# Two-layer mLSTM, convolution and retention mixer with adaptive layer norms and FFN

A Trainium2 kernel in Tile, and a series of changes to it. Each change is traced through the code, then its result is given.

The kernel runs two layers over 384 tokens, each made of a mixer with mLSTM, convolution and retention paths followed by a gated FFN. Most weights arrive by DMA in `wraw` tiles, are split into `F32R` high and low parts, and are multiplied on the tensor engine into one-bank `ps` tiles. Python generators (`threads`) and the lists `fillers` and `dvq` are advanced by `tick`, which fixes where their instructions stand in code order. Most modulation vectors are built by `ada_steps`, which collects sums in `mrows` and delivers them to `modT` in SBUF and `gdr` in DRAM. Tile orders readers behind writers that come earlier in code order, and each tag's `bufs` slots pass from tile to tile as the last access of the older one ends.

## The inputs

The reference program's inputs, by name, type and shape:

~~~text
x_prompt: float32 [1, 128, 1024]
x_sample: float32 [1, 256, 1024]
state_mlstm_C: float32 [1, 2, 2, 4, 128, 128]
state_mlstm_n: float32 [1, 2, 2, 4, 128]
state_mlstm_m: float32 [1, 2, 2, 4]
state_ret_S: float32 [1, 2, 2, 4, 128, 128]
c: float32 [1, 1024]
c_ctx: float32 [1024]
ada_w: float32 [2, 1024, 6144]
ada_b: float32 [2, 6144]
in_w: float32 [2, 1024, 8208]
mlstm_gate_b: float32 [2, 4, 4]
mlstm_norm_w: float32 [2, 512]
mlstm_out_w: float32 [2, 512, 1024]
conv_w: float32 [2, 31, 512]
conv_b: float32 [2, 512]
conv_ln_w: float32 [2, 512]
conv_ln_b: float32 [2, 512]
conv_out_w: float32 [2, 512, 1024]
ret_decay: float32 [2, 2, 4]
ret_norm_w: float32 [2, 512]
ret_out_w: float32 [2, 512, 1024]
out_w: float32 [2, 1024, 1024]
ln1_w: float32 [2, 1024]
ln1_b: float32 [2, 1024]
ln2_w: float32 [2, 1024]
ln2_b: float32 [2, 1024]
ffn_w13: float32 [2, 1024, 5632]
ffn_w2: float32 [2, 2816, 1024]
~~~

## The kernel

This version passes the check below. Parts that the changes do not touch are left out, as marked.

~~~python
from contextlib import ExitStack
import numpy as np
import concourse.bass as bass
import concourse.tile as tile
from concourse import mybir
from concourse._compat import with_exitstack
F32 = mybir.dt.float32
F32R = mybir.dt.float32r
AF = mybir.ActivationFunctionType
ALU = mybir.AluOpType
P = 128
D = 1024
KT = 8
T = 384
NT = 3
DEPTH = 2
NH = 4
W = 512
FF = 2816
KF = FF // P
CK = 31
PAD = 15
CW = 399
UW = 429
ALPHA = (2.0 * DEPTH) ** 0.25
KSC = 128.0 ** -0.5
EPS = 1e-5
BIG = 3.0e38
M6 = 11
WRAW = 3
WADA = 1
TAPS1, TAPS2 = 2.6, 3.2
FILL = 0.3
LEADN = 4
AORD = {(0, 0): ((1, 1, 0, 16),), (0, 1): ((0, 1),), (0, 4): ((1, 2, 0, 16),), (0, 5): ((0, 2),),
        (1, 3): ((1, 3, 0, 16),), (1, 5): ((0, 3),)}
URG = 200
AFF = 5
WHI = 5
WLO = 4
NB = {512: 3, 429: 4, T: 6, 256: 4, P: 4}
O_MQ, O_MK, O_MV, O_MO, O_MG = 0, 512, 1024, 1536, 2048
O_CA, O_CG = 2064, 2576
O_RQ, O_RK, O_RV, O_RG, O_GM = 3088, 3600, 4112, 4624, 5136
C_ID, C_SELM, C_UO = 0, 128, 130
C_OL, C_MF, C_MB, C_J = C_UO + 128, C_UO + 384, C_UO + 512, C_UO + 768
C_SEL = C_J + 4
C_DIST = C_SEL + 8
C_COS = C_DIST + T
C_SIN = C_COS + 256
C_S16 = C_SIN + 256
C_W = C_S16 + 16
def const_array():
# ... lines 54 to 83 left out
    for c in range(16):
        a[c, C_S16 + c] = 1
        a[16 + c, C_S16 + c] = 1
    return a
@with_exitstack
def tile_kernel(ctx: ExitStack, tc: tile.TileContext, a: dict, o: list):
    nc = tc.nc
    mm = nc.tensor.matmul
    tr = nc.tensor.transpose
    act = nc.scalar.activation
    tt = nc.vector.tensor_tensor
    ts_ = nc.vector.tensor_scalar
    stt = nc.vector.scalar_tensor_tensor
    y_prompt, y_sample, new_C, new_n, new_m, new_S = o
    ctx.enter_context(nc.allow_non_contiguous_dma(reason="small vectors and strided weight columns"))
    cst = ctx.enter_context(tc.tile_pool(name="cst", bufs=1))
    wp = ctx.enter_context(tc.tile_pool(name="wp", bufs=1))
    big = ctx.enter_context(tc.tile_pool(name="big", bufs=1))
    sm = ctx.enter_context(tc.tile_pool(name="sm", bufs=1))
    pp = ctx.enter_context(tc.tile_pool(name="pp", bufs=8, space=bass.MemoryType.PSUM))
    dr = ctx.enter_context(tc.tile_pool(name="dr", bufs=1, space=bass.MemoryType.DRAM))
    def psum(name="ps"):
        return pp.tile([P, 512], F32, tag="ps", name=name)
    def m6(shape=(P, 4, T), dt=F32, name="m6"):
        return big.tile(list(shape), dt, tag="m6", name=name, bufs=M6)
    def tmp(shape, tag, bufs=2, dt=F32):
        n = 1
        for v in shape[1:]:
            n *= v
        if n in NB and bufs != 1:
            return sm.tile(list(shape), dt, tag=f"w{n}", name=tag, bufs=NB[n])
        return sm.tile(list(shape), dt, tag=tag, name=tag, bufs=bufs)
    threads = []
    fillers = []
    dvq = []
    rate = {"fill": 0.0, "acc": 0.0, "taps": 0.0, "tacc": 0.0}
    def urgent():
        return tc.high_priority(offset=URG)
    def spawn(gen, delay=0):
        th = [delay, gen]
        threads.append(th)
        return th
    def step(th):
        try:
            th[0] = next(th[1]) or 0
        except StopIteration:
            threads.remove(th)
    def finish(th):
        while th in threads:
            step(th)
    def fill(n=1):
        for _ in range(min(n, len(fillers))):
            fillers.pop(0)()
    def taps(n):
        for _ in range(min(n, len(dvq))):
            dvq.pop(0)()
    def tick(w=1.0):
        for th in list(threads):
            if th[0] > 0:
                th[0] -= 1
            else:
                step(th)
        rate["acc"] += w * rate["fill"]
        while rate["acc"] >= 1.0:
            rate["acc"] -= 1.0
            fill()
        rate["tacc"] += w * rate["taps"]
        n = int(rate["tacc"])
        rate["tacc"] -= n
        taps(n)
    craw = cst.tile([P, 2, KT], F32, tag="craw", name="craw")
    nc.sync.dma_start(craw[:, 0, :], a["c_ctx"].rearrange("(k p) -> p k", p=P))
    nc.sync.dma_start(craw[:, 1, :], a["c"].rearrange("o (k p) -> p (o k)", p=P))
    cc = cst.tile([P, C_W], F32, tag="cc", name="cc")
    nc.sync.dma_start(cc[:, 0:C_UO], a["consts"][:, 0:C_UO])
    ident = cc[:, C_ID:C_ID + P]
    selm = cc[:, C_SELM:C_SELM + 2]
    UO = cc[:, C_UO:C_UO + P]
    OL = cc[:, C_OL:C_OL + 256]
    MF = cc[:, C_MF:C_MF + 256]
    MB = cc[:, C_MB:C_MB + 256]
    jcol = [cc[:, C_J + i:C_J + i + 1] for i in range(4)]
    dist = cc[:, C_DIST:C_DIST + T]
    cosE = cc[:, C_COS:C_COS + 256]
    sinE = cc[:, C_SIN:C_SIN + 256]
    sel16 = cc[0:32, C_S16:C_S16 + 16]
    x = [cst.tile([P, D], F32, tag=f"x{t}", name=f"x{t}") for t in range(NT)]
    cs = cst.tile([P, KT, 32], F32, tag="cs", name="cs")
    nc.vector.memset(cs, 0.0)
    for m in range(2):
        act(cs[:, :, m], craw[:, m, :], AF.Silu)
    half = cst.tile([P, 4], F32, tag="half", name="half")
    nc.gpsimd.memset(half, -0.5)
    def split(hi, lo, src):
        nc.scalar.copy(hi, src)
        tt(lo, src, hi.bitcast(F32), op=ALU.subtract)
    def wraw(src, nk=4):
        raw = wp.tile([P, 4, 512], F32, tag="wraw", name="wraw", bufs=WRAW)[:, 0:nk, :]
        nc.sync.dma_start(raw, src.rearrange("(k p) f -> p k f", p=P))
        return raw
    def whl(shape, *srcs):
        hi = wp.tile(shape, F32R, tag="whi", name="whi", bufs=WHI)
        lo = wp.tile(shape, F32R, tag="wlo", name="wlo", bufs=WLO)
        k = 0
        for src in srcs:
            n = src.shape[1]
            split(hi[:, k:k + n, :], lo[:, k:k + n, :], src)
            k += n
        return hi, lo
    def wrows(src, nk):
        out = []
        for k0 in range(0, nk, 4):
            n = min(4, nk - k0)
            raw = wraw(src[k0 * P:(k0 + n) * P, :], n)
            for k in range(0, n, 2):
                hi, lo = whl([P, 2, 512], raw[:, k:k + 2, :])
                out += [(hi[:, i, :], lo[:, i, :]) for i in range(2)]
        return out
    def wcols(src, nk, ncols):
        cw = 1024 // nk
        for c0 in range(0, ncols, 512):
            n = min(512, ncols - c0)
            raws = []
            for k in range(0, nk, 4):
                raw = wp.tile([P, 4, n], F32, tag="wraw", name="wraw", bufs=WRAW)
                nc.sync.dma_start(raw, src[k * P:(k + 4) * P, c0:c0 + n].rearrange("(k p) f -> p k f", p=P))
                raws.append(raw)
            for q0 in range(0, n, 2 * cw):
                parts = [whl([P, nk, cw], *[r[:, :, q:q + cw] for r in raws]) for q in range(q0, min(n, q0 + 2 * cw), cw)]
                for hi, lo in parts:
                    for j in range(0, cw, P):
                        yield [(hi[:, k, j:j + P], lo[:, k, j:j + P]) for k in range(nk)]
    def accum(out, pairs, first=True, last=True):
        n = len(pairs)
        for i, ((sh, sl), (vh, vl)) in enumerate(pairs):
            mm(out, sh, vh, start=(first and i == 0), stop=False)
            mm(out, sh, vl, start=False, stop=False)
            mm(out, sl, vh, start=False, stop=(last and i == n - 1))
    class Act:
        def __init__(self, nk, name):
            self.t = [(m6(dt=F32R, name=name + "h"), m6(dt=F32R, name=name + "l")) for _ in range((nk + 3) // 4)]
        def part(self, k, s=slice(0, T)):
            h, l_ = self.t[k // 4]
            return h[:, k % 4, s], l_[:, k % 4, s]
        def put(self, k, src):
            split(*self.part(k), src)
        def put4(self, q, t, src):
            s = slice(t * P, (t + 1) * P)
            h, l_ = self.t[q]
            split(h[:, :, s], l_[:, :, s], src)
    def colsA(src, ncols, ha, nk, evac, first=0):
        for j, w in enumerate(wcols(src, nk, ncols)):
            ps = psum()
            accum(ps[:, 0:T], [(w[k], ha.part(k)) for k in range(nk)])
            evac(ps[:, 0:T], first + j)
            tick(nk / KT)
    def tokB(ha, w, t, mid=None):
        ps = psum()
        s = slice(t * P, (t + 1) * P)
        pairs = [(ha.part(k, s), w[k]) for k in range(len(w))]
        if mid is None:
            accum(ps, pairs)
        else:
            n = len(w) * LEADN // 8
            accum(ps, pairs[:n], True, False)
            mid()
            accum(ps, pairs[n:], False, True)
        return ps
    def make_hT(ha, t, S, B):
        m = 0 if t == 0 else 1
        for q in range(2):
            ps = psum()
            for j in range(4):
                f = 4 * q + j
                tr(ps[:, j * P:(j + 1) * P], x[t][:, f * P:(f + 1) * P], ident)
            with urgent():
                hf = tmp((P, 4, P), "hf")
                for j in range(4):
                    f = 4 * q + j
                    act(hf[:, j, :], ps[:, j * P:(j + 1) * P], AF.Identity,
                        bias=B[:, f, m:m + 1], scale=S[:, f, m:m + 1])
                h, l_ = ha.t[q]
                s = slice(t * P, (t + 1) * P)
                nc.vector.tensor_copy(h[:, :, s], hf)
                tt(l_[:, :, s], hf, h[:, :, s].bitcast(F32), op=ALU.subtract)
    def rstd(out, var, shape):
        ve = tmp(shape, "rs_ve")
        ts_(ve, var, EPS, None, op0=ALU.add)
        nc.gpsimd.tensor_tensor(out, ve, half[:, 0:shape[1]], op=ALU.pow)
    def log_sigmoid(out, src, n):
        ab = tmp(n, "ls_ab", 1)
# ... lines 275 to 277 left out
        mn = tmp(n, "ls_mn", 1)
        ts_(mn, src, 0.0, None, op0=ALU.min)
        d = tmp(n, "ls_d", 1)
        ts_(d, e, 2.0, None, op0=ALU.add)
        r = tmp(n, "ls_r", 1)
        nc.vector.reciprocal(r, d)
        s = tmp(n, "ls_s", 1)
        tt(s, e, r, op=ALU.mult)
        s2 = tmp(n, "ls_s2", 1)
        tt(s2, s, s, op=ALU.mult)
        p = tmp(n, "ls_p0", 1)
        ts_(p, s2, 1.0 / 17.0, None, op0=ALU.mult)
        for i in range(7, 0, -1):
            q = tmp(n, f"ls_p{i % 2}", 1)
            stt(q, p, 1.0 / (2 * i + 1), s2, op0=ALU.add, op1=ALU.mult)
            p = q
        q = tmp(n, "ls_q", 1)
        stt(q, p, 1.0, s, op0=ALU.add, op1=ALU.mult)
        stt(out, q, -2.0, mn, op0=ALU.mult, op1=ALU.add)
    modT = [cst.tile([P, 3, 16, 2], F32, tag=f"modT{l}", name=f"modT{l}") for l in range(DEPTH)]
    gdr = [[[dr.tile([1, D], F32, tag=f"g{l}{s}{m}", name=f"g{l}{s}{m}") for m in range(2)] for s in range(2)]
           for l in range(DEPTH)]
    def mrows():
        rows = sm.tile([P, 512], F32, tag="mrows", name="mrows", bufs=1)
        nc.gpsimd.memset(rows, 0.0)
        return rows
    def ada_steps(l, b):
        st = {}
        def one(k):
            def go():
                if k == 0:
                    st["ps"] = psum("adaps")
                    rows = st["rows"] = mrows()
                    for m in range(2):
                        nc.sync.dma_start(rows[m::32],
                                          a["ada_b"][l, b * 2048:(b + 1) * 2048].rearrange("(g n) -> g n", n=512))
                wt = wp.tile([P, 2048], F32, tag="wada", name="wada", bufs=WADA)
                nc.sync.dma_start(wt, a["ada_w"][l, k * P:(k + 1) * P, b * 2048:(b + 1) * 2048])
                for g in range(4):
                    mm(st["ps"][32 * g:32 * g + 32, :], cs[:, k, :], wt[:, 512 * g:512 * g + 512],
                       start=(k == 0), stop=(k == KT - 1))
                if k == KT - 1:
                    rows = st["rows"]
                    tt(rows, st["ps"], rows, op=ALU.add)
                    if b > 0:
                        g0 = 0 if b == 1 else 2
                        for m in range(2):
                            for g in range(2):
                                r = 32 * (g0 + g) + m
                                nc.gpsimd.dma_start(gdr[l][b - 1][m][0:1, g * 512:(g + 1) * 512], rows[r:r + 1, :])
            return go
        def fin():
            ps = psum()
            for q in range(4):
                tr(ps[:, q * P:(q + 1) * P], st["rows"][:, q * P:(q + 1) * P], ident)
            nc.vector.tensor_copy(
                modT[l][:, b, :, :].rearrange("p (g q) m -> p q g m", q=4),
                ps.rearrange("p (q g r) -> p q g r", q=4, r=32)[:, :, :, 0:2])
        return [one(k) for k in range(KT)] + [fin]
    def mod_affine(shift, scale, w, b):
        S = tmp((P, KT, 2), "modS")
        ts_(S, scale, 1.0, None, op0=ALU.add)
        B = tmp((P, KT, 2), "modB")
        for m in range(2):
            tt(B[:, :, m], S[:, :, m], b, op=ALU.mult)
            tt(B[:, :, m], B[:, :, m], shift[:, :, m], op=ALU.add)
            tt(S[:, :, m], S[:, :, m], w, op=ALU.mult)
        return S, B
    def ln_consts(l, s):
        srcs = [gdr[l][s][m][0:1, :] for m in range(2)] + [a[f"ln{s + 1}_{nm}"][l:l + 1, :] for nm in ("w", "b")]
        tiles = [m6((P, 3, 512), name="lnc") for _ in range(3)]
        got = []
        for i in range(8):
            g = tiles[i // 3][:, i % 3, :]
            hf = i % 2
            nc.sync.dma_start(g, srcs[i // 2][:, hf * 512:(hf + 1) * 512].to_broadcast([P, 512]))
            got.append(g)
        return {(k, hf): got[2 * k + hf] for k in range(4) for hf in range(2)}
    bns = {}
    def resid(t, hf, ps, lc, first, stats):
        s = slice(hf * 512, (hf + 1) * 512)
        g = tmp((P, 512), "gmix")
        tt(g, ps, lc[0 if t == 0 else 1, hf], op=ALU.mult)
        if first:
            stt(x[t][:, s], x[t][:, s], ALPHA, g, op0=ALU.mult, op1=ALU.add)
        else:
            tt(x[t][:, s], x[t][:, s], g, op=ALU.add)
        if stats:
            if hf == 0:
                bns[t] = tmp((P, 2, 6), f"bn{t}", 1)
            nc.vector.bn_stats(bns[t][:, hf, :], x[t][:, s])
    def norm(t, lc=None):
        mv = tmp((P, 2), "mv")
        nc.vector.bn_aggr(mv, bns.pop(t))
        rs = tmp((P, 1), "rs")
        rstd(rs, mv[:, 1:2], (P, 1))
        for hf in range(2):
            v = x[t][:, hf * 512:(hf + 1) * 512]
            if lc is None:
                ts_(v, v, mv[:, 0:1], rs, op0=ALU.subtract, op1=ALU.mult)
            else:
                stt(v, v, mv[:, 0:1], lc[2, hf], op0=ALU.subtract, op1=ALU.mult)
                stt(v, v, rs, lc[3, hf], op0=ALU.mult, op1=ALU.add)
    def affines(lc):
        for t in range(NT):
            for hf in range(2):
                v = x[t][:, hf * 512:(hf + 1) * 512]
                tc.keep_in_program_order(tt(v, v, lc[2, hf], op=ALU.mult))
                tt(v, v, lc[3, hf], op=ALU.add)
                yield 0
    def proj(src, w, lc, first, final=False, after=None):
        nk = w.shape[0] // P
        late = []
        for hf in range(2):
            wl = wrows(w[:, hf * 512:(hf + 1) * 512], nk)
            for t in range(NT):
                ps = tokB(src, wl, t)
                if final and hf == 1:
                    with urgent():
                        resid(t, hf, ps, lc, first, final)
                        norm(t, lc if after is None else None)
                else:
                    resid(t, hf, ps, lc, first, final)
                if final and hf == 1:
                    if after is None:
                        put_out(t)
                    else:
                        late.append(t)
                        if len(late) > 1:
                            after(late.pop(0))
                tick()
        return lambda: [after(t) for t in late]
    def put_out(t):
        for hf in range(2):
            s = slice(hf * 512, (hf + 1) * 512)
            if t == 0:
                nc.sync.dma_start(y_prompt[0, :, s], x[0][:, s])
            else:
                nc.sync.dma_start(y_sample[0, (t - 1) * P:t * P, s], x[t][:, s])
    def pv(l, v, n):
        return pvec[:, l, v:v + n]
    def put_v(dst, e):
        return lambda ps, t: nc.scalar.copy(dst[:, t, :, 0:e], ps.rearrange("p (h e) -> p h e", e=e))
    def alloc_v():
        v1 = sm.tile([P, NT, NH, 129], F32, tag="v1", name="v1", bufs=1)
        nc.gpsimd.memset(v1[:, :, :, 128:129], 1.0)
        return v1
    def mixing(l, ha, v1, rv):
        inw = a["in_w"][l]
        C0 = sm.tile([P, 2, NH, 129], F32, tag="st", name="C0", bufs=1)
# ... lines 428 to 441 left out
        R = tmp((P, T), "R", 1)
        RM = tmp((P, T), "RM", 1, F32R)
# ... lines 444 to 446 left out
        def gates(ps):
            GG = m6((P, NT, 3, P), name="GG")
# ... lines 449 to 455 left out
            with urgent():
                nc.vector.tensor_copy(natG, pt[:, 0:48].rearrange("p (t c) -> p t c", c=16))
                gv = natG.rearrange("p t (d g h) -> p t d g h", d=2, g=2)
                X = tmp((P, NT, 2, NH), "X", 1)
# ... lines 460 to 497 left out
        def scores(kT, qT, h):
            b1, b2 = psum("sc1"), psum("sc2")
            mm(b1[:, 0:P], kT[:, h, 0:P], qT[:, h, 0:P], start=True, stop=True)
            mm(b1[:, P:T], kT[:, h, P:256], qT[:, h, P:T], start=True, stop=True)
            mm(b2[:, 0:256], kT[:, h, 256:T], qT[:, h, P:T], start=True, stop=True)
            return b1, b2
        def knat(kT):
            ps = psum()
            for h in range(NH):
                tr(ps[:, h * P:(h + 1) * P], kT[:, h, 0:P], ident)
            kn = sm.tile([P, NH, P], F32, tag="kn", name="kn", bufs=1)
            nc.scalar.copy(kn, ps.rearrange("p (h e) -> p h e", e=P))
            return kn
        def headnorm(src, dst, h):
            mvv = tmp((P, NT, 2), "hmv")
            for t in range(NT):
                bn = tmp((P, 6), "hbn")
                nc.vector.bn_stats(bn, src[t])
                nc.vector.bn_aggr(mvv[:, t, :], bn)
            rs = tmp((P, NT), "hrs")
            rstd(rs, mvv[:, :, 1], (P, NT))
            nb = tmp((P, NT), "hnb")
            stt(nb, mvv[:, :, 0], -1.0, rs, op0=ALU.mult, op1=ALU.mult)
            for t in range(NT):
                act(dst[:, t, h, :], src[t], AF.Identity, bias=nb[:, t:t + 1], scale=rs[:, t:t + 1])
# ... lines 523 to 596 left out
        def rheads():
            hcN = m6((P, NT, NH, P), name="hcN")
            hc.append(hcN)
            S0 = sm.tile([P, 2, NH, P], F32, tag="st", name="S0", bufs=1)
# ... lines 601 to 612 left out
            for h in range(NH):
# ... lines 614 to 656 left out
                headnorm([ob[:, t * P:(t + 1) * P] for t in range(NT)], hcN, h)
        def roped(dst, sc):
            def go(ps, j):
                xs = tmp((P, T), "ropex")
                act(xs[:, P:T], ps[:, P:T], AF.Copy, scale=sc)
                act(dst[:, j, 0:P], ps[:, 0:P], AF.Copy, scale=sc)
                sh = tmp((P, 256), "ropes")
                nc.vector.stream_shuffle(sh, xs[:, P:T], [i ^ 1 for i in range(32)])
                tt(sh, sh, sinE, op=ALU.mult)
                tt(dst[:, j, P:T], xs[:, P:T], cosE, op=ALU.mult)
                tt(dst[:, j, P:T], dst[:, j, P:T], sh, op=ALU.add)
            return go
        def put_sig(ps, j):
            act(xc[:, j, :], ps, AF.Sigmoid)
        def put_u(ps, j):
            s_ = xc[:, j, :]
            u = tmp((P, UW), "u")
            nc.gpsimd.memset(u, 0.0)
            tt(u[:, PAD:PAD + P], ps[:, 0:P], s_[:, 0:P], op=ALU.mult)
            tt(u[:, 2 * PAD + P:2 * PAD + T], ps[:, P:T], s_[:, P:T], op=ALU.mult)
            st = {}
            def tap(k):
                def go():
                    wk = cwt[:, l, 4 * k + j:4 * k + j + 1]
                    if k == 0:
                        st["a"] = tmp((P, UW), "cacc")
                        ts_(st["a"][:, 0:CW], u[:, 0:CW], wk, pv(l, V_CB + j, 1), op0=ALU.mult, op1=ALU.add)
                    elif k < CK - 1:
                        ac = st["a"][:, 0:CW]
                        tc.keep_in_program_order(stt(ac, u[:, k:k + CW], wk, ac, op0=ALU.mult, op1=ALU.add))
                    else:
                        for o0, o1, n in ((0, 0, P), (P, P + PAD, 256)):
                            stt(xc[:, j, o0:o0 + n], u[:, k + o1:k + o1 + n], wk, st["a"][:, o1:o1 + n],
                                op0=ALU.mult, op1=ALU.add)
                return go
            dvq.extend(tap(k) for k in range(CK))
        def put_mo(ps, j):
            act(moT[:, j, :], ps, AF.Sigmoid)
        def put_rg(ps, j):
            s_ = tmp((P, T), "sig")
            act(s_, ps, AF.Sigmoid)
            tt(rgT[:, j, :], ps, s_, op=ALU.mult)
        def gated(src, gT, vec, A_):
            for h in range(NH):
                ps = psum()
                for t in range(NT):
                    tr(ps[:, t * P:(t + 1) * P], src[:, t, h, :], ident)
                f = tmp((P, T), "gf")
                stt(f, ps[:, 0:T], pv(l, vec + h, 1), gT[:, h, :], op0=ALU.mult, op1=ALU.mult)
                A_.put(h, f)
                yield 0
        wg = tmp((P, KT, 16), "wg")
        nc.sync.dma_start(wg, inw[:, O_MG:O_MG + 16].rearrange("(k p) f -> p k f", p=P))
        wgr = tmp((P, KT, 32), "wgr", 2, F32R)
        split(wgr[:, :, 0:16], wgr[:, :, 16:32], wg)
        ps = psum()
        for k in range(KT):
            for i in range(2):
                mm(ps[0:32, 0:T], wgr[:, k, :], ha.part(k)[i], start=(k == 0 and i == 0), stop=(k == KT - 1 and i == 1))
        thG = spawn(gates(ps[0:32, 0:T]))
        tick()
        mqT, mkT = m6(name="mqT"), m6(name="mkT")
        colsA(inw[:, O_MQ:O_MQ + W], W, ha, KT, lambda p_, j: nc.scalar.copy(mqT[:, j, :], p_))
        colsA(inw[:, O_MK:O_MK + W], W, ha, KT, lambda p_, j: act(mkT[:, j, :], p_, AF.Copy, scale=KSC))
        finish(thG)
        haN = m6((P, NT, NH, P), name="haN")
        hc, got = [], []
        def heads():
            yield from mheads()
            while not got:
                yield 0
            yield from rheads()
        thH = spawn(heads())
        xc = m6((P, NH, T), name="xc")
        rate["taps"] = TAPS1
        colsA(inw[:, O_CG:O_CG + W], W, ha, KT, put_sig)
        colsA(inw[:, O_CA:O_CA + W], W, ha, KT, put_u)
        rqT, rkT = m6(name="rqT"), m6(name="rkT")
        colsA(inw[:, O_RK:O_RK + W], W, ha, KT, roped(rkT, KSC))
        put_q = roped(rqT, 1.0)
        def put_q0(ps, j):
            put_q(ps, j)
            got.append(j)
        colsA(inw[:, O_RQ:O_RQ + W], W, ha, KT, put_q0)
        moT = m6(name="moT")
        colsA(inw[:, O_MO:O_MO + W], W, ha, KT, put_mo)
        hA = Act(4, "hA")
        thA = spawn(gated(haN, moT, V_MN, hA))
        rgT = m6(name="rgT")
        colsA(inw[:, O_RG:O_RG + W], W, ha, KT, put_rg)
        finish(thA)
        finish(thH)
        rate["taps"] = TAPS2
        hC = Act(4, "hC")
        thC = spawn(gated(hc[0], rgT, V_RN, hC))
        mg = [m6(name="mg0"), m6(name="mg1")]
        def branch(br, ow, src, first, ready):
            for c0 in range(0, D, 512):
                g0 = O_GM + br * D + c0
                sg = []
                def put_g(p_, j):
                    s_ = tmp((P, T), "sig")
                    act(s_, p_, AF.Sigmoid)
                    sg.append(s_)
                def put_y(p_, j):
                    f = c0 // P + j
                    dst = mg[f // 4][:, f % 4, :]
                    if first:
                        tt(dst, p_, sg[j], op=ALU.mult)
                    else:
                        tt(sg[j], p_, sg[j], op=ALU.mult)
                        tt(dst, dst, sg[j], op=ALU.add)
                colsA(inw[:, g0:g0 + 512], 512, ha, KT, put_g)
                ready()
                colsA(a[ow][l][:, c0:c0 + 512], 512, src, 4, put_y)
        def conv_norm():
            taps(1000)
            xn = m6((P, NT, 512), name="xn")
            for t in range(NT):
                ps = psum()
                for j in range(NH):
                    tr(ps[:, j * P:(j + 1) * P], xc[:, j, t * P:(t + 1) * P], ident)
                bn = tmp((P, 6), "hbn")
                nc.vector.bn_stats(bn, ps)
                mv = tmp((P, 2), "mv")
                nc.vector.bn_aggr(mv, bn)
                rs = tmp((P, 1), "rs")
                rstd(rs, mv[:, 1:2], (P, 1))
                ts_(xn[:, t, :], ps, mv[:, 0:1], rs, op0=ALU.subtract, op1=ALU.mult)
            yield 1
            for j in range(NH):
                ps = psum()
                for t in range(NT):
                    tr(ps[:, t * P:(t + 1) * P], xn[:, t, j * P:(j + 1) * P], ident)
                f = tmp((P, T), "gf")
                act(f, ps[:, 0:T], AF.Silu, scale=pv(l, V_CLW + j, 1), bias=pv(l, V_CLB + j, 1))
                hB.put(j, f)
        branch(0, "mlstm_out_w", hA, True, lambda: None)
        finish(thC)
        branch(2, "ret_out_w", hC, False, lambda: None)
# ... lines 797 to 804 left out
    def ffn_in(l, h2, k0, n, lead=None):
        fA = Act(n, "fA")
        w = a["ffn_w13"][l]
        c0 = k0 * P
        if lead is not None:
            sgB = []
            wl = wrows(w[:, FF + c0:FF + c0 + 512], KT)
            for t in range(NT):
                ps = tokB(h2, wl, t, lead if t == NT - 2 else None)
                s_ = tmp((P, 512), "sgB")
                act(s_, ps, AF.Silu)
                sgB.append(s_)
                tick()
            wl = wrows(w[:, c0:c0 + 512], KT)
            def turn(t):
                ps = psum()
                for j in range(4):
                    tr(ps[:, j * P:(j + 1) * P], sgB[t][:, j * P:(j + 1) * P], ident)
                fA.put4(0, t, ps.rearrange("p (j c) -> p j c", c=P))
            for t in range(NT):
                ps = tokB(h2, wl, t)
                tt(sgB[t], ps, sgB[t], op=ALU.mult)
                if t:
                    turn(t - 1)
                tick()
            late = [lambda: turn(NT - 1)]
            c0 += 512
        else:
            late = []
        for c1 in range(c0, (k0 + n) * P, 256):
            sg = {}
            def put_g(ps, j):
                sg[j] = tmp((P, T), "sig")
                act(sg[j], ps, AF.Silu)
            def put_a(ps, j):
                f = tmp((P, T), "gf")
                tt(f, ps, sg[j], op=ALU.mult)
                fA.put(j, f)
            colsA(w[:, FF + c1:FF + c1 + 256], 256, h2, KT, put_g, c1 // P - k0)
            for f in late:
                f()
            late = []
            colsA(w[:, c1:c1 + 256], 256, h2, KT, put_a, c1 // P - k0)
        return fA
    ha = Act(KT, "h1")
    inw = a["in_w"][0]
    S = tmp((P, KT, 2), "modS")
    B = tmp((P, KT, 2), "modB")
# ... lines 853 to 871 left out
    for f in range(KT):
# ... lines 873 to 878 left out
        else:
            nc.vector.tensor_copy(dst, ps[:, 0:T])
    def ada_part(q, u0, u1, st={}):
        tiles, rows = aq[q]
        if u0 == 0:
            st["ps"] = psum("adaps")
        ps = st["ps"]
        for u in range(u0, u1):
            s, k = divmod(u, 8)
            g = k % 4
            mm(ps[32 * g:32 * g + 32, s * 256:(s + 1) * 256], cs[:, k, :], tiles[u // 6][:, u % 6, :],
               start=(k < 4), stop=(k >= 4))
        if u1 == 16:
            tt(rows, ps, rows, op=ALU.add)
# ... lines 893 to 911 left out
    def load_v(h):
        for i, off in enumerate((O_MV, O_RV)):
            raws[h, i] = wraw(inw[h * 512:h * 512 + 512, off:off + 512])
    for q in range(4):
        if q == 0:
# ... lines 917 to 923 left out
        for i in range(2):
            k0 = (2 * q) % 4
            hi, lo = whl([P, 2, 512], raws[q // 2, i][:, k0:k0 + 2, :])
            for t in range(NT):
                if q == 0:
                    vacc[i, t] = psum("vacc")
                accum(vacc[i, t], [(ha.part(2 * q + k, slice(t * P, (t + 1) * P)), (hi[:, k, :], lo[:, k, :]))
                                   for k in range(2)], q == 0, q == 3)
                for fn, *args in AORD.get((q, n), ()):
                    (ada_part if fn else ada_mod)(*args)
                n += 1
    rv = m6((P, NT, NH, P), name="rv")
    for i, dst in enumerate((v1, rv)):
        for t in range(NT):
            put_v(dst, P)(vacc[i, t], t)
    nc.sync.dma_start(cc[:, C_UO:C_W], a["consts"][:, C_UO:C_W])
    sel = cst.tile([P, 8], F32R, tag="sel", name="sel")
    nc.scalar.copy(sel, cc[:, C_SEL:C_SEL + 8])
    rd = cst.tile([P, 16], F32, tag="rd", name="rd")
    nc.sync.dma_start(rd, a["ret_decay"].rearrange("l d h -> (l d h)").partition_broadcast(P))
    lg = cst.tile([P, 16], F32, tag="lg", name="lg")
    pvec = cst.tile([P, DEPTH, P], F32, tag="pvec", name="pvec")
    cwt = cst.tile([P, DEPTH, P], F32, tag="cwt", name="cwt")
    V_MN, V_CB, V_CLW, V_CLB, V_RN, V_L1W, V_L1B, V_L2W, V_L2B = 0, 4, 8, 12, 16, 20, 28, 36, 44
    def vectors():
        log_sigmoid(lg, rd, (P, 16))
        for l in range(DEPTH):
            vr = tmp((P, P), "vr")
            nc.gpsimd.memset(vr, 0.0)
            for r0, nm, n in ((V_MN, "mlstm_norm_w", 4), (V_CB, "conv_b", 4), (V_CLW, "conv_ln_w", 4),
                              (V_CLB, "conv_ln_b", 4), (V_RN, "ret_norm_w", 4), (V_L1W, "ln1_w", 8),
                              (V_L1B, "ln1_b", 8), (V_L2W, "ln2_w", 8), (V_L2B, "ln2_b", 8)):
                nc.sync.dma_start(vr[r0:r0 + n, :], a[nm][l].rearrange("(n p) -> n p", p=P))
            cr = tmp((P, P), "vr")
            nc.gpsimd.memset(cr, 0.0)
            nc.sync.dma_start(cr[0:124, :], a["conv_w"][l].rearrange("k (n p) -> (k n) p", p=P))
            yield 1
            ps = psum()
            tr(ps[:, 0:P], vr, ident)
            tr(ps[:, P:256], cr, ident)
            nc.vector.tensor_copy(pvec[:, l, :], ps[:, 0:P])
            nc.vector.tensor_copy(cwt[:, l, :], ps[:, P:256])
    spawn(vectors())
    fillers += ada_steps(0, 1) + ada_steps(0, 2) + ada_steps(1, 0) + ada_steps(1, 1) + ada_steps(1, 2)
    rate["fill"] = FILL
    aff = []
    for l in range(DEPTH):
        mA = mixing(l, ha, v1, rv)
        while l == 0 and len(fillers) > 27:
            fill()
        while aff:
            finish(aff.pop())
        S2, B2 = mod_affine(modT[l][:, 1, 8:16, :], modT[l][:, 2, 0:8, :], pv(l, V_L1W, 8), pv(l, V_L1B, 8))
        h2 = Act(KT, "h2")
        lc = ln_consts(l, 0)
        def after1(t):
            make_hT(h2, t, S2, B2)
            if t == NT - 1:
                aff.append(spawn(affines(lc), AFF))
        lead = proj(mA, a["out_w"][l], lc, True, True, after1)
        lc2 = None
        for k0, n in ((0, 8), (8, 6), (14, 8)):
            fA = ffn_in(l, h2, k0, n, lead if k0 == 0 else None)
            if lc2 is None:
                lc2 = ln_consts(l, 1)
            w2 = a["ffn_w2"][l, k0 * P:(k0 + n) * P, :]
            while aff:
                finish(aff.pop())
            if k0 + n < KF:
                proj(fA, w2, lc2, k0 == 0)
            elif l + 1 < DEPTH:
                while len(fillers) > 18:
                    fill()
                S1, B1 = mod_affine(modT[l + 1][:, 0, 0:8, :], modT[l + 1][:, 0, 8:16, :],
                                    pv(l, V_L2W, 8), pv(l, V_L2B, 8))
                ha = Act(KT, "h1")
                def after2(t):
                    make_hT(ha, t, S1, B1)
                    if t == NT - 1:
                        aff.append(spawn(affines(lc2), AFF))
                lead2 = proj(fA, w2, lc2, False, True, after2)
                v1 = alloc_v()
                rv = m6((P, NT, NH, P), name="rv")
                for off, dst in ((O_MV, v1), (O_RV, rv)):
                    wl = wrows(a["in_w"][l + 1][:, off:off + 512], KT)
                    for t in range(NT):
                        put_v(dst, P)(tokB(ha, wl, t, lead2 if t == NT - 2 and off == O_MV else None), t)
                        tick()
            else:
                proj(fA, w2, lc2, False, True)
_INS = ['x_prompt', 'x_sample', 'state_mlstm_C', 'state_mlstm_n', 'state_mlstm_m', 'state_ret_S', 'c', 'c_ctx',
        'ada_w', 'ada_b', 'in_w', 'mlstm_gate_b', 'mlstm_norm_w', 'mlstm_out_w', 'conv_w', 'conv_b', 'conv_ln_w',
        'conv_ln_b', 'conv_out_w', 'ret_decay', 'ret_norm_w', 'ret_out_w', 'out_w', 'ln1_w', 'ln1_b', 'ln2_w',
        'ln2_b', 'ffn_w13', 'ffn_w2']
_OUTS = [(1, 128, 1024), (1, 256, 1024), (1, 2, 2, 4, 128, 128), (1, 2, 2, 4, 128), (1, 2, 2, 4), (1, 2, 2, 4, 128, 128)]
def kernel(**inputs):
# ... lines 1020 to 1023 left out
    for name in _INS:
        v = np.ascontiguousarray(inputs[name])
        arrays[f"in_{name}_dram"] = v
        args[name] = nc.dram_tensor(f"in_{name}_dram", v.shape, mybir.dt.from_np(v.dtype), kind="ExternalInput").ap()
    v = const_array()
    arrays["consts_dram"] = v
    args["consts"] = nc.dram_tensor("consts_dram", v.shape, F32, kind="ExternalInput").ap()
    outs = [nc.dram_tensor(f"out_{i}_dram", s, F32, kind="ExternalOutput").ap() for i, s in enumerate(_OUTS)]
    with tile.TileContext(nc) as tc:
        tile_kernel(tc, args, outs)
    r = _run(nc, [arrays], core_ids=[0])
    return tuple(r.results[0][f"out_{i}_dram"] for i in range(len(_OUTS)))
~~~

## The check

Each version is built for the chip and then run in the instruction-level simulator with its race detector on. The run must end, and the outputs must be finite and agree with the reference within bounds. A version can fail by a data race (a PSUM bank conflict among them), a semaphore race, a deadlock, NaN or inf, wrong values, a read of memory that it has not written, or a refusal by the build. The simulator fills memory that was never written with NaN and refuses most reads of bytes that still belong to an earlier tile. Tile gives a tile its slot at its first write; tiles of one tag take their slots in the order in which the code first writes them, while other ready work may be reordered; a deadlock over slots is found when the kernel is built.

## Change 1, to the kernel above

This one passes the check and is taken as given; some later changes start from it.

~~~diff
--- before.py
+++ after.py
@@ -29,7 +29,7 @@
 M6 = 11
 WRAW = 3
 WADA = 1
-TAPS1, TAPS2 = 2.6, 3.2
+TAPS1, TAPS2 = 2.0, 4.5
 FILL = 0.3
 LEADN = 4
 AORD = {(0, 0): ((1, 1, 0, 16),), (0, 1): ((0, 1),), (0, 4): ((1, 2, 0, 16),), (0, 5): ((0, 2),),
@@ -311,11 +311,14 @@
                     for m in range(2):
                         nc.sync.dma_start(rows[m::32],
                                           a["ada_b"][l, b * 2048:(b + 1) * 2048].rearrange("(g n) -> g n", n=512))
-                wt = wp.tile([P, 2048], F32, tag="wada", name="wada", bufs=WADA)
-                nc.sync.dma_start(wt, a["ada_w"][l, k * P:(k + 1) * P, b * 2048:(b + 1) * 2048])
+                wts = []
+                for i in range(2):
+                    wt = wp.tile([P, 1024], F32, tag="wada", name="wada", bufs=WADA)
+                    c0 = b * 2048 + i * 1024
+                    nc.sync.dma_start(wt, a["ada_w"][l, k * P:(k + 1) * P, c0:c0 + 1024])
+                    wts += [wt[:, 0:512], wt[:, 512:1024]]
                 for g in range(4):
-                    mm(st["ps"][32 * g:32 * g + 32, :], cs[:, k, :], wt[:, 512 * g:512 * g + 512],
-                       start=(k == 0), stop=(k == KT - 1))
+                    mm(st["ps"][32 * g:32 * g + 32, :], cs[:, k, :], wts[g], start=(k == 0), stop=(k == KT - 1))
                 if k == KT - 1:
                     rows = st["rows"]
                     tt(rows, st["ps"], rows, op=ALU.add)
@@ -720,24 +723,18 @@
         colsA(inw[:, O_MK:O_MK + W], W, ha, KT, lambda p_, j: act(mkT[:, j, :], p_, AF.Copy, scale=KSC))
         finish(thG)
         haN = m6((P, NT, NH, P), name="haN")
-        hc, got = [], []
+        rqT, rkT = m6(name="rqT"), m6(name="rkT")
+        hc = []
         def heads():
             yield from mheads()
-            while not got:
-                yield 0
             yield from rheads()
         thH = spawn(heads())
+        colsA(inw[:, O_RQ:O_RQ + W], W, ha, KT, roped(rqT, 1.0))
+        colsA(inw[:, O_RK:O_RK + W], W, ha, KT, roped(rkT, KSC))
         xc = m6((P, NH, T), name="xc")
         rate["taps"] = TAPS1
         colsA(inw[:, O_CG:O_CG + W], W, ha, KT, put_sig)
         colsA(inw[:, O_CA:O_CA + W], W, ha, KT, put_u)
-        rqT, rkT = m6(name="rqT"), m6(name="rkT")
-        colsA(inw[:, O_RK:O_RK + W], W, ha, KT, roped(rkT, KSC))
-        put_q = roped(rqT, 1.0)
-        def put_q0(ps, j):
-            put_q(ps, j)
-            got.append(j)
-        colsA(inw[:, O_RQ:O_RQ + W], W, ha, KT, put_q0)
         moT = m6(name="moT")
         colsA(inw[:, O_MO:O_MO + W], W, ha, KT, put_mo)
         hA = Act(4, "hA")
~~~

## Change 2, on top of change 1

~~~diff
--- before.py
+++ after.py
@@ -28,7 +28,8 @@
 BIG = 3.0e38
 M6 = 11
 WRAW = 3
-WADA = 1
+WADA = 2
+ADV = 0.7
 TAPS1, TAPS2 = 2.0, 4.5
 FILL = 0.3
 LEADN = 4
@@ -116,7 +117,8 @@
     threads = []
     fillers = []
     dvq = []
-    rate = {"fill": 0.0, "acc": 0.0, "taps": 0.0, "tacc": 0.0}
+    adq = []
+    rate = {"fill": 0.0, "acc": 0.0, "taps": 0.0, "tacc": 0.0, "ada": 0.0, "aacc": 0.0}
     def urgent():
         return tc.high_priority(offset=URG)
     def spawn(gen, delay=0):
@@ -151,6 +153,11 @@
         n = int(rate["tacc"])
         rate["tacc"] -= n
         taps(n)
+        rate["aacc"] += w * rate["ada"]
+        while rate["aacc"] >= 1.0:
+            rate["aacc"] -= 1.0
+            if adq:
+                adq.pop(0)()
     craw = cst.tile([P, 2, KT], F32, tag="craw", name="craw")
     nc.sync.dma_start(craw[:, 0, :], a["c_ctx"].rearrange("(k p) -> p k", p=P))
     nc.sync.dma_start(craw[:, 1, :], a["c"].rearrange("o (k p) -> p (o k)", p=P))
@@ -172,6 +179,10 @@
     nc.vector.memset(cs, 0.0)
     for m in range(2):
         act(cs[:, :, m], craw[:, m, :], AF.Silu)
+    one2 = cst.tile([P, 2, 32], F32, tag="one2", name="one2")
+    nc.vector.memset(one2, 0.0)
+    for m in range(2):
+        nc.vector.memset(one2[:, m, m:m + 1], 1.0)
     half = cst.tile([P, 4], F32, tag="half", name="half")
     nc.gpsimd.memset(half, -0.5)
     def split(hi, lo, src):
@@ -337,6 +348,69 @@
                 modT[l][:, b, :, :].rearrange("p (g q) m -> p q g m", q=4),
                 ps.rearrange("p (q g r) -> p q g r", q=4, r=32)[:, :, :, 0:2])
         return [one(k) for k in range(KT)] + [fin]
+    def ada_vector(l, bs):
+        units = [(b, g, k) for b in bs for g in range(4) for k in range(0, KT, 2)]
+        wts, acc, st = {}, {}, {}
+        def load(i):
+            if i < len(units):
+                b, g, k = units[i]
+                c0 = b * 2048 + g * 512
+                wts[i] = wp.tile([P, 2, 512], F32, tag="wada", name="wadv", bufs=WADA)
+                nc.gpsimd.dma_start(wts[i], a["ada_w"][l, k * P:(k + 2) * P, c0:c0 + 512].rearrange(
+                    "(k p) f -> p k f", p=P))
+        def close(b, g):
+            ac = acc.pop((b, g))
+            if g == 0:
+                st["ps"] = psum("adaps")
+            for m in range(2):
+                for q in range(4):
+                    mm(st["ps"][32 * q:32 * q + 32, g * P:(g + 1) * P], one2[:, m, :], ac[:, m, q * P:(q + 1) * P],
+                       start=(m == 0), stop=(m == 1))
+            if g < 3:
+                return
+            rows = mrows()
+            for m in range(2):
+                nc.sync.dma_start(rows[m::32].rearrange("q (g c) -> q g c", c=P),
+                                  a["ada_b"][l, b * 2048:(b + 1) * 2048].rearrange("(g q c) -> q g c", q=4, c=P))
+            tt(rows, st["ps"], rows, op=ALU.add)
+            if b > 0:
+                g0 = 0 if b == 1 else 2
+                for m in range(2):
+                    for q in range(4):
+                        r = 32 * q + m
+                        nc.gpsimd.dma_start(
+                            gdr[l][b - 1][m].rearrange("o (g q c) -> o q g c", q=4, c=P)[:, q],
+                            rows[r:r + 1, g0 * P:(g0 + 2) * P].rearrange("o (g c) -> o g c", c=P))
+            def fin():
+                ps = psum()
+                for i in range(4):
+                    tr(ps[:, i * P:(i + 1) * P], rows[:, i * P:(i + 1) * P], ident)
+                nc.vector.tensor_copy(
+                    modT[l][:, b, :, :].rearrange("p (g q) m -> p g q m", q=4),
+                    ps.rearrange("p (g q r) -> p g q r", g=4, r=32)[:, :, :, 0:2])
+            adq.insert(2, fin)
+        def one(i):
+            b, g, k = units[i]
+            def go():
+                if i == 0:
+                    load(0)
+                load(i + 1)
+                if k == 0:
+                    acc[b, g] = sm.tile([P, 2, 512], F32, tag=("st", "v1")[g % 2], name="adacc", bufs=1)
+                ac = acc[b, g]
+                wt = wts.pop(i)
+                for kk in range(2):
+                    for m in range(2):
+                        c_ = cs[:, k + kk, m:m + 1]
+                        if k + kk == 0:
+                            ts_(ac[:, m, :], wt[:, kk, :], c_, None, op0=ALU.mult)
+                        else:
+                            stt(ac[:, m, :], wt[:, kk, :], c_, ac[:, m, :], op0=ALU.mult, op1=ALU.add)
+                if k == 2 and i >= 4:
+                    close(*units[i - 4][0:2])
+            return go
+        adq.extend(one(i) for i in range(len(units)))
+        adq.extend([lambda: None, lambda: close(*units[-1][0:2]), lambda: None, lambda: None])
     def mod_affine(shift, scale, w, b):
         S = tmp((P, KT, 2), "modS")
         ts_(S, scale, 1.0, None, op0=ALU.add)
@@ -961,13 +1035,15 @@
             nc.vector.tensor_copy(pvec[:, l, :], ps[:, 0:P])
             nc.vector.tensor_copy(cwt[:, l, :], ps[:, P:256])
     spawn(vectors())
-    fillers += ada_steps(0, 1) + ada_steps(0, 2) + ada_steps(1, 0) + ada_steps(1, 1) + ada_steps(1, 2)
+    fillers += ada_steps(0, 1) + ada_steps(0, 2) + ada_steps(1, 2)
     rate["fill"] = FILL
     aff = []
     for l in range(DEPTH):
         mA = mixing(l, ha, v1, rv)
-        while l == 0 and len(fillers) > 27:
+        while l == 0 and len(fillers) > 9:
             fill()
+        if l == 0:
+            rate["fill"] = 0.0
         while aff:
             finish(aff.pop())
         S2, B2 = mod_affine(modT[l][:, 1, 8:16, :], modT[l][:, 2, 0:8, :], pv(l, V_L1W, 8), pv(l, V_L1B, 8))
@@ -978,9 +1054,13 @@
             if t == NT - 1:
                 aff.append(spawn(affines(lc), AFF))
         lead = proj(mA, a["out_w"][l], lc, True, True, after1)
+        if l == 0:
+            ada_vector(1, (0, 1))
         lc2 = None
         for k0, n in ((0, 8), (8, 6), (14, 8)):
             fA = ffn_in(l, h2, k0, n, lead if k0 == 0 else None)
+            if l == 0:
+                rate["ada"] = ADV
             if lc2 is None:
                 lc2 = ln_consts(l, 1)
             w2 = a["ffn_w2"][l, k0 * P:(k0 + n) * P, :]
@@ -989,8 +1069,9 @@
             if k0 + n < KF:
                 proj(fA, w2, lc2, k0 == 0)
             elif l + 1 < DEPTH:
-                while len(fillers) > 18:
-                    fill()
+                while adq:
+                    adq.pop(0)()
+                rate["fill"] = FILL
                 S1, B1 = mod_affine(modT[l + 1][:, 0, 0:8, :], modT[l + 1][:, 0, 8:16, :],
                                     pv(l, V_L2W, 8), pv(l, V_L2B, 8))
                 ha = Act(KT, "h1")
~~~

The change computes layer 1's first two modulation blocks on the vector engine through `ada_vector`, queued in `adq`, and keeps `ada_steps(1, 2)` as fillers. Two things are to be checked: whether every `ada_steps` group that has taken the single `mrows` slot is finished before `close` takes it, and whether the `st` and `v1` slots are free whenever `adacc` is first written.

`ada_steps` yields nine entries: `one(0)` takes the only `mrows` slot and `fin` is the last reader of `rows`. During the first `mixing`, `tick` pops fillers at 0.3 per unit of weight. The weight is 1 after `spawn(gates(...))`, 8 × 4 for the projections and 12 per `branch`. Branches 0 and 2 leave gate block 1 to the conv path that `conv_norm` prepares, so three give 36. Then 69 × 0.3 = 20.7, or 20 pops: 18 finish layer 0 and two open `ada_steps(1, 2)`. With seven entries left `len(fillers) > 9` is false, and `rate["fill"] = 0.0` stops the group with `mrows` held.

`finish(thH)` has ended the mixer's use of `st` and `v1`. `close(0, 3)` calls `mrows()` and waits. Block 0's `fin` transposes those new rows into a `ps` tile, and the `adaps` tile of `close(1, 0)` comes behind it in tag `ps`. So block 1, group 0 keeps the one `st` slot and group 2 waits for it. Two unread `wadv` tiles fill both `wada` slots. The open group's remaining loads stand behind them in that tag, so its `fin` never frees `mrows`.

Verdict: it deadlocks.

Result: the version deadlocked.

~~~text
DeadlockException: Deadlock detected!
Tile mrows_6121 (needed by I-6122, InstMemset from kernel.py::313) is waiting for a slot of tag 'mrows' (without tag= or offset=, a tile's tag is its name) of pool 'sm' (bufs=1); all of that tag's slots are held by mrows_4016.
Tile adacc_6612 (needed by I-6613, InstTensorScalarPtr from kernel.py::406) is waiting for a slot of tag 'st' of pool 'sm' (bufs=1); all of that tag's slots are held by adacc_6075.
Tile wadv_6662 (needed by I-6663, InstDMACopy from kernel.py::359) is waiting for a slot of tag 'wada' of pool 'wp' (bufs=2); all of that tag's slots are held by wadv_6534, wadv_6610.
[cut]
~~~

## Change 3, on top of change 1

~~~diff
--- before.py
+++ after.py
@@ -28,7 +28,8 @@
 BIG = 3.0e38
 M6 = 11
 WRAW = 3
-WADA = 1
+WADA = 2
+ADV = 0.7
 TAPS1, TAPS2 = 2.0, 4.5
 FILL = 0.3
 LEADN = 4
@@ -116,7 +117,8 @@
     threads = []
     fillers = []
     dvq = []
-    rate = {"fill": 0.0, "acc": 0.0, "taps": 0.0, "tacc": 0.0}
+    adq = []
+    rate = {"fill": 0.0, "acc": 0.0, "taps": 0.0, "tacc": 0.0, "ada": 0.0, "aacc": 0.0}
     def urgent():
         return tc.high_priority(offset=URG)
     def spawn(gen, delay=0):
@@ -151,6 +153,11 @@
         n = int(rate["tacc"])
         rate["tacc"] -= n
         taps(n)
+        rate["aacc"] += w * rate["ada"]
+        while rate["aacc"] >= 1.0:
+            rate["aacc"] -= 1.0
+            if adq:
+                adq.pop(0)()
     craw = cst.tile([P, 2, KT], F32, tag="craw", name="craw")
     nc.sync.dma_start(craw[:, 0, :], a["c_ctx"].rearrange("(k p) -> p k", p=P))
     nc.sync.dma_start(craw[:, 1, :], a["c"].rearrange("o (k p) -> p (o k)", p=P))
@@ -172,6 +179,10 @@
     nc.vector.memset(cs, 0.0)
     for m in range(2):
         act(cs[:, :, m], craw[:, m, :], AF.Silu)
+    one2 = cst.tile([P, 2, 32], F32, tag="one2", name="one2")
+    nc.vector.memset(one2, 0.0)
+    for m in range(2):
+        nc.vector.memset(one2[:, m, m:m + 1], 1.0)
     half = cst.tile([P, 4], F32, tag="half", name="half")
     nc.gpsimd.memset(half, -0.5)
     def split(hi, lo, src):
@@ -337,6 +348,69 @@
                 modT[l][:, b, :, :].rearrange("p (g q) m -> p q g m", q=4),
                 ps.rearrange("p (q g r) -> p q g r", q=4, r=32)[:, :, :, 0:2])
         return [one(k) for k in range(KT)] + [fin]
+    def ada_vector(l, bs):
+        units = [(b, g, k) for b in bs for g in range(4) for k in range(0, KT, 2)]
+        wts, acc, st = {}, {}, {}
+        def load(i):
+            if i < len(units):
+                b, g, k = units[i]
+                c0 = b * 2048 + g * 512
+                wts[i] = wp.tile([P, 2, 512], F32, tag="wada", name="wadv", bufs=WADA)
+                nc.gpsimd.dma_start(wts[i], a["ada_w"][l, k * P:(k + 2) * P, c0:c0 + 512].rearrange(
+                    "(k p) f -> p k f", p=P))
+        def close(b, g):
+            ac = acc.pop((b, g))
+            if g == 0:
+                st["ps"] = psum("adaps")
+            for m in range(2):
+                for q in range(4):
+                    mm(st["ps"][32 * q:32 * q + 32, g * P:(g + 1) * P], one2[:, m, :], ac[:, m, q * P:(q + 1) * P],
+                       start=(m == 0), stop=(m == 1))
+            if g < 3:
+                return
+            rows = mrows()
+            for m in range(2):
+                nc.sync.dma_start(rows[m::32].rearrange("q (g c) -> q g c", c=P),
+                                  a["ada_b"][l, b * 2048:(b + 1) * 2048].rearrange("(g q c) -> q g c", q=4, c=P))
+            tt(rows, st["ps"], rows, op=ALU.add)
+            if b > 0:
+                g0 = 0 if b == 1 else 2
+                for m in range(2):
+                    for q in range(4):
+                        r = 32 * q + m
+                        nc.gpsimd.dma_start(
+                            gdr[l][b - 1][m].rearrange("o (g q c) -> o q g c", q=4, c=P)[:, q],
+                            rows[r:r + 1, g0 * P:(g0 + 2) * P].rearrange("o (g c) -> o g c", c=P))
+            def fin():
+                ps = psum()
+                for i in range(4):
+                    tr(ps[:, i * P:(i + 1) * P], rows[:, i * P:(i + 1) * P], ident)
+                nc.vector.tensor_copy(
+                    modT[l][:, b, :, :].rearrange("p (g q) m -> p g q m", q=4),
+                    ps.rearrange("p (g q r) -> p g q r", g=4, r=32)[:, :, :, 0:2])
+            adq.insert(2, fin)
+        def one(i):
+            b, g, k = units[i]
+            def go():
+                if i == 0:
+                    load(0)
+                load(i + 1)
+                if k == 0:
+                    acc[b, g] = sm.tile([P, 2, 512], F32, tag=("st", "v1")[g % 2], name="adacc", bufs=1)
+                ac = acc[b, g]
+                wt = wts.pop(i)
+                for kk in range(2):
+                    for m in range(2):
+                        c_ = cs[:, k + kk, m:m + 1]
+                        if k + kk == 0:
+                            ts_(ac[:, m, :], wt[:, kk, :], c_, None, op0=ALU.mult)
+                        else:
+                            stt(ac[:, m, :], wt[:, kk, :], c_, ac[:, m, :], op0=ALU.mult, op1=ALU.add)
+                if k == 2 and i >= 4:
+                    close(*units[i - 4][0:2])
+            return go
+        adq.extend(one(i) for i in range(len(units)))
+        adq.extend([lambda: None, lambda: close(*units[-1][0:2]), lambda: None, lambda: None])
     def mod_affine(shift, scale, w, b):
         S = tmp((P, KT, 2), "modS")
         ts_(S, scale, 1.0, None, op0=ALU.add)
@@ -961,13 +1035,15 @@
             nc.vector.tensor_copy(pvec[:, l, :], ps[:, 0:P])
             nc.vector.tensor_copy(cwt[:, l, :], ps[:, P:256])
     spawn(vectors())
-    fillers += ada_steps(0, 1) + ada_steps(0, 2) + ada_steps(1, 0) + ada_steps(1, 1) + ada_steps(1, 2)
+    fillers += ada_steps(0, 1) + ada_steps(0, 2) + ada_steps(1, 2)
     rate["fill"] = FILL
     aff = []
     for l in range(DEPTH):
         mA = mixing(l, ha, v1, rv)
-        while l == 0 and len(fillers) > 27:
+        while l == 0 and fillers:
             fill()
+        if l == 0:
+            rate["fill"] = 0.0
         while aff:
             finish(aff.pop())
         S2, B2 = mod_affine(modT[l][:, 1, 8:16, :], modT[l][:, 2, 0:8, :], pv(l, V_L1W, 8), pv(l, V_L1B, 8))
@@ -978,9 +1054,13 @@
             if t == NT - 1:
                 aff.append(spawn(affines(lc), AFF))
         lead = proj(mA, a["out_w"][l], lc, True, True, after1)
+        if l == 0:
+            ada_vector(1, (0, 1))
         lc2 = None
         for k0, n in ((0, 8), (8, 6), (14, 8)):
             fA = ffn_in(l, h2, k0, n, lead if k0 == 0 else None)
+            if l == 0:
+                rate["ada"] = ADV
             if lc2 is None:
                 lc2 = ln_consts(l, 1)
             w2 = a["ffn_w2"][l, k0 * P:(k0 + n) * P, :]
@@ -989,8 +1069,10 @@
             if k0 + n < KF:
                 proj(fA, w2, lc2, k0 == 0)
             elif l + 1 < DEPTH:
-                while len(fillers) > 18:
-                    fill()
+                while adq:
+                    adq.pop(0)()
+                fillers += ada_steps(1, 2)
+                rate["fill"] = FILL
                 S1, B1 = mod_affine(modT[l + 1][:, 0, 0:8, :], modT[l + 1][:, 0, 8:16, :],
                                     pv(l, V_L2W, 8), pv(l, V_L2B, 8))
                 ha = Act(KT, "h1")
~~~

The change moves layer 1's first two modulation blocks to `ada_vector`, drains all `fillers` after the first `mixing`, and queues `ada_steps(1, 2)` again later. Two things are to be checked: whether `modT[1]` block 2 and `gdr[1][1]` are complete at every read although they are written twice, and whether the new column order in `rows` reaches `modT` and `gdr` as their readers expect.

The first `ada_steps(1, 2)` is in the initial `fillers`, and `while l == 0 and fillers:` empties that list, `fin` included, before `ada_vector` starts. The second copy is appended once `adq` is empty. Its nine entries need a tick weight of at most 30 at 0.3: `proj` gives 6, the `v1` and `rv` loop 6, and layer 1's `mixing` at least 57. `mod_affine` of layer 1 and `ln_consts(1, 1)` stand after that `mixing`, so they are ordered behind both writes, which carry equal values. Each `mrows` tile is also read by its own `fin` before the next is taken.

`one2[:, m, :]` holds ones only in column `m`, so `close` puts block column 512g + 128q + c at row 32q + m, column 128g + c. The `ada_b` load uses `"(g q c) -> q g c"`, the same map. `fin` transposes chunk g and stores to index 4g + q of `modT`, which is column 128(4g + q) + p. The `gdr` store undoes the map with `"o (g q c) -> o q g c"`, so its readers find columns in natural order.

Verdict: it passes the check.

Result: the version passed the check.

## Change 4, on top of change 3

~~~diff
--- before.py
+++ after.py
@@ -30,7 +30,7 @@
 WRAW = 3
 WADA = 2
 ADV = 0.7
-TAPS1, TAPS2 = 2.0, 4.5
+TAPS1, TAPS2 = 2.6, 3.2
 FILL = 0.3
 LEADN = 4
 AORD = {(0, 0): ((1, 1, 0, 16),), (0, 1): ((0, 1),), (0, 4): ((1, 2, 0, 16),), (0, 5): ((0, 2),),
@@ -356,7 +356,7 @@
                 b, g, k = units[i]
                 c0 = b * 2048 + g * 512
                 wts[i] = wp.tile([P, 2, 512], F32, tag="wada", name="wadv", bufs=WADA)
-                nc.gpsimd.dma_start(wts[i], a["ada_w"][l, k * P:(k + 2) * P, c0:c0 + 512].rearrange(
+                nc.sync.dma_start(wts[i], a["ada_w"][l, k * P:(k + 2) * P, c0:c0 + 512].rearrange(
                     "(k p) f -> p k f", p=P))
         def close(b, g):
             ac = acc.pop((b, g))
@@ -797,18 +797,24 @@
         colsA(inw[:, O_MK:O_MK + W], W, ha, KT, lambda p_, j: act(mkT[:, j, :], p_, AF.Copy, scale=KSC))
         finish(thG)
         haN = m6((P, NT, NH, P), name="haN")
-        rqT, rkT = m6(name="rqT"), m6(name="rkT")
-        hc = []
+        hc, got = [], []
         def heads():
             yield from mheads()
+            while not got:
+                yield 0
             yield from rheads()
         thH = spawn(heads())
-        colsA(inw[:, O_RQ:O_RQ + W], W, ha, KT, roped(rqT, 1.0))
-        colsA(inw[:, O_RK:O_RK + W], W, ha, KT, roped(rkT, KSC))
         xc = m6((P, NH, T), name="xc")
         rate["taps"] = TAPS1
         colsA(inw[:, O_CG:O_CG + W], W, ha, KT, put_sig)
         colsA(inw[:, O_CA:O_CA + W], W, ha, KT, put_u)
+        rqT, rkT = m6(name="rqT"), m6(name="rkT")
+        colsA(inw[:, O_RK:O_RK + W], W, ha, KT, roped(rkT, KSC))
+        put_q = roped(rqT, 1.0)
+        def put_q0(ps, j):
+            put_q(ps, j)
+            got.append(j)
+        colsA(inw[:, O_RQ:O_RQ + W], W, ha, KT, put_q0)
         moT = m6(name="moT")
         colsA(inw[:, O_MO:O_MO + W], W, ha, KT, put_mo)
         hA = Act(4, "hA")
@@ -1071,7 +1077,6 @@
             elif l + 1 < DEPTH:
                 while adq:
                     adq.pop(0)()
-                fillers += ada_steps(1, 2)
                 rate["fill"] = FILL
                 S1, B1 = mod_affine(modT[l + 1][:, 0, 0:8, :], modT[l + 1][:, 0, 8:16, :],
                                     pv(l, V_L2W, 8), pv(l, V_L2B, 8))
~~~

The change restores the earlier tap rates and the `got`-gated projection order, issues the `wadv` loads from `nc.sync`, and drops the second `ada_steps(1, 2)`. Two things are to be checked: whether `wadv` loads waiting for a `wada` slot on the sync queue leave every other load able to proceed, and whether the remaining `ada_steps(1, 2)` writes `modT[1]` block 2 and `gdr[1][1]` before their readers.

`one(i)` calls `load(i + 1)`, and tag `wada` has two slots. From i = 1 on, the slot it takes was that of unit i − 1, whose only readers, the `ts_` and `stt` calls, stand in `one(i - 1)`. They need their own earlier load, `cs`, and an `adacc` slot. For the first two groups that slot held the mixer's tiles, whose use `finish(thH)` has ended; after that its previous tile was two groups back and is read by a `close` that stands at `k == 2` of the group between. `close` needs `mrows`, which is free because `fillers` was emptied first and block 0's `fin` stands before block 1's last `close`. Every wait of a `wadv` load on the sync queue thus points to earlier code, and a later `wraw` load is delayed by it without feeding it.

The initial `fillers` holds 27 entries, the last nine being `ada_steps(1, 2)`. `while l == 0 and fillers:` runs those that the first `mixing` has left. With `b` = 2, `one(7)` stores to `gdr[1][1]` and `fin` writes `modT[1]` block 2. Their readers, `mod_affine` and `ln_consts(1, 1)`, belong to the iteration `l` = 1. The gated projections and tap rates are now line for line those of the printed kernel.

Verdict: it passes the check.

Result: the version passed the check.

## Change 5, on top of change 3

~~~diff
--- before.py
+++ after.py
@@ -1035,12 +1035,12 @@
             nc.vector.tensor_copy(pvec[:, l, :], ps[:, 0:P])
             nc.vector.tensor_copy(cwt[:, l, :], ps[:, P:256])
     spawn(vectors())
-    fillers += ada_steps(0, 1) + ada_steps(0, 2) + ada_steps(1, 2)
+    fillers += ada_steps(0, 1) + ada_steps(0, 2)
     rate["fill"] = FILL
     aff = []
     for l in range(DEPTH):
         mA = mixing(l, ha, v1, rv)
-        while l == 0 and fillers:
+        while l == 0 and len(fillers) > 9:
             fill()
         if l == 0:
             rate["fill"] = 0.0
@@ -1071,7 +1071,6 @@
             elif l + 1 < DEPTH:
                 while adq:
                     adq.pop(0)()
-                fillers += ada_steps(1, 2)
                 rate["fill"] = FILL
                 S1, B1 = mod_affine(modT[l + 1][:, 0, 0:8, :], modT[l + 1][:, 0, 8:16, :],
                                     pv(l, V_L2W, 8), pv(l, V_L2B, 8))
~~~

The change takes both uses of `ada_steps(1, 2)` out of `fillers` and stops the drain after the first `mixing` at nine entries. Two things are to be checked: whether `ada_steps(0, 2)` has finished before `mod_affine` reads `modT[0]` block 2, and whether `modT[1]` block 2 and `gdr[1][1]` are written before layer 1 reads them.

`fillers` now holds 18 entries, nine for each of `ada_steps(0, 1)` and `ada_steps(0, 2)`. The first `mixing` ticks with weight 1 after `spawn(gates(...))`, 8 × 4 in the projections and 12 per `branch`. Branches 0 and 2 leave gate block 1 to the conv path of `conv_norm`, so the total is 69. At 0.3 the eighteenth pop falls near weight 60, and the list is empty before the `while` is reached. `modT[0]` block 2 is written before `mod_affine` reads it.

For layer 1, `ada_vector(1, (0, 1))` writes blocks 0 and 1 of `modT[1]` and, for `b` = 1, `gdr[1][0]`. No call is left that names layer 1 and block 2. In the iteration `l` = 1, `mod_affine` receives `modT[l][:, 2, 0:8, :]` as `scale`, and `ts_(S, scale, 1.0, None, op0=ALU.add)` reads those never-written bytes. `gdr[1][1]` lacks a writer too, but `ln_consts(1, 1)` loads into `m6` tiles that follow `fA` in that tag, and `fA` comes from `h2`, which needs `S2`. The read of `modT[1]` is therefore met first.

Verdict: it reads memory that it has not written, or goes out of bounds.

Result: the version read memory that it had not written, or went out of bounds.

~~~text
RuntimeError: Attempt to read data for sbuf tensor modT1_91 (id: 15) accessed memory that's uninitialized
~~~
